# A change to a kernel

A Trainium2 kernel in raw Bass. Each change is traced through the code before it is run; then its result is given, and at the end why.

## The inputs

From the reference program:

~~~python
D_MODEL = 1024
BATCH = 1
SEQ = 256
DEPTH = 1
D_MIX = D_MODEL
RWKV_WIDTH = D_MIX // 2
RWKV_HEAD_DIM = 64
RWKV_HEADS = RWKV_WIDTH // RWKV_HEAD_DIM
DECAY_LORA = 64
ICLR_LORA = 64
GATE_LORA = 128
GLA_V_WIDTH = D_MIX - RWKV_WIDTH
GLA_HEADS = 4
GLA_DV = GLA_V_WIDTH // GLA_HEADS
GLA_DK = GLA_DV // 2
GLA_K_WIDTH = GLA_HEADS * GLA_DK
GLA_GATE_LORA = 16
GLA_TAU = 16.0
GLA_CHUNK = 16
N_GROUPS = 4
EXPERTS_PER_GROUP = 8
N_EXPERTS = N_GROUPS * EXPERTS_PER_GROUP
TOP_K = 2
D_EXPERT = 512
MOE_BLOCK = 128
RMS_EPS = 1e-6
RWKV_GN_EPS = 64e-5
RWKV_SPLITS = (RWKV_WIDTH, RWKV_WIDTH, RWKV_WIDTH, DECAY_LORA, DECAY_LORA, ICLR_LORA, ICLR_LORA, GATE_LORA)
GLA_SPLITS = (GLA_K_WIDTH, GLA_K_WIDTH, GLA_V_WIDTH, GLA_GATE_LORA, GLA_GATE_LORA, GLA_V_WIDTH)
RWKV_COLS = sum(RWKV_SPLITS)
D_IN_PROJ = RWKV_COLS + sum(GLA_SPLITS)
DEPTH_2 = 2
GRID_W = 64
CTX_LEN = 256
HEAD_DIM = 64
A_HEADS = 8
A_KV_HEADS = 2
A_GROUP = A_HEADS // A_KV_HEADS
B_HEADS = 4
C_GROUPS = 4
def setup_inputs(seed=0):
    out = dict(first_inputs(seed))
    for name, value in second_inputs(seed + 1).items():
        if name != "x":
            out[name + "_2"] = value
    return out
def setup_inputs(seed=0):
    import zlib
    import numpy as np
    out = dict(_drawn_inputs(seed))
    spreads = {}
    factors = {'rw_w2_f': 2.878,
     'rw_w2_b': 5.372,
     'rw_a0_b': 3.223,
     'rw_k_k': 2.775,
     'rw_ln_b': 8.0,
     'moe_b_coarse': 5.755,
     'moe_b_fine': 4.007,
     'norm_g_2': 2.901,
     'qk_g_2': 8.0,
     'diff_lam_2': 5.869,
     'diff_subln_g_2': 6.459}
    for name, (base, spread) in spreads.items():
        noise = np.random.default_rng([zlib.crc32(name.encode()), seed]).standard_normal(out[name].shape)
        drawn = base * np.exp(spread * noise) if base else spread * noise
        out[name] = jnp.asarray(drawn.astype(out[name].dtype))
    for name, factor in factors.items():
        out[name] = (out[name] * factor).astype(out[name].dtype)
    return out
~~~

## The kernel

This version passes the check below. Parts that the changes do not touch are left out, as marked.

~~~python
from contextlib import ExitStack
import math
import numpy as np
import concourse.bass as bass
from concourse import mybir
F32 = mybir.dt.float32
F32R = mybir.dt.float32r
BF16 = mybir.dt.bfloat16
U16 = mybir.dt.uint16
ACT = mybir.ActivationFunctionType
ALU = mybir.AluOpType
AX_X = mybir.AxisListType.X
P = 128
D = 1024
KT = D // P
TX = 256
T2 = 2 * TX
RW = 512
NCH = RW // P
HD = 64
NG = 4
EPG = 8
NE = NG * EPG
DE = 512
DFF = 2816
NMOD = 9
RMS_EPS = 1e-6
GN_EPS = 64e-5
KAPPA = math.exp(-0.5)
TAU = 16.0
SLAB = 2048
NSLOT = 9
FB = 256
FT = FB // P
S_WIN = 0
N_WIN = 14
S_ADA = S_WIN + N_WIN
N_ADA = 2 * NMOD * D // FB
S_WOUT = S_ADA + N_ADA
S_MOE = S_WOUT + 4
B_MOE = NE * DE // FB
S_LAYER = S_MOE + 3 * B_MOE
B_FFN = DFF // FB
L_FFN0 = 0
L_WIN = 3 * B_FFN
L_MERGE = L_WIN + 11
L_WOUT = L_MERGE + 18
L_FFN1 = L_WOUT + 4
N_LAYER = L_FFN1 + 3 * B_FFN
NSLABS = S_LAYER + 2 * N_LAYER
SMALL = [("ln1", 8), ("mu", 15), ("w0", 8), ("a0", 8), ("kk", 4), ("ka", 4), ("rk", 4), ("lnw", 4),
         ("lnb", 4), ("gb", 4), ("gn", 4), ("ln2", 8), ("lnf", 8), ("rb", 36), ("ng", 48), ("qkg", 8),
         ("sub", 2), ("lam", 8), ("bada", 144), ("c", 16), ("eps", 3)]
MIXP = [("router", 288), ("w2", 512), ("a2", 512), ("g2", 512), ("gw2", 256)]
ATTC = [("cs", 1024), ("c128", 128), ("s128", 128), ("cos", 256), ("sin", 256)]
KEEPC = [("ident", 128), ("o1024", 128), ("o128", 128), ("bo64", 128), ("rot", 128)]
MASKC = [("mask4", 1024), ("level", 1792), ("reset", 1024)]
ADA_KK, ADA_PREP, ADA_MAT, ADA_GLA, ADA_GMAT = 4, 12, 1, 8, 2
def places(layout):
    at, out = 0, {}
    for name, n in layout:
        out[name] = (at, n)
        at += n
    return out, at
def build(nc, slabs, xT, ctxT, small, mixp, attc, keepc, maskc, out):
    SM, NSM = places(SMALL)
    MP, NMP = places(MIXP)
    CA, NCA = places(ATTC)
    CK, NCK = places(KEEPC)
    CM, NCM = places(MASKC)
    ctx = ExitStack()
    with ctx:
        def sb(name, n):
            return ctx.enter_context(nc.sbuf_tensor(name, [P, n], F32))
# ... lines 75 to 88 left out
        def over(name, base, first, n):
            return nc.alloc_sbuf_tensor_at(name, [P, n], F32R, offset=base + 4 * first)
# ... lines 91 to 94 left out
        W_WHI = KT * T2 + 3 * 2 * FT * T2
        whi = over("whi", wk_at, W_WHI, 3 * SLAB)
        W_FS = W_WHI + 3 * SLAB
        bank = [ctx.enter_context(nc.psum_tensor(f"bank{i}", [P, 512], F32)) for i in range(8)]
        def v3(t, off, a, b):
            return t[:, off:off + a * b].rearrange("p (a b) -> p a b", b=b)
        def v4(t, off, a, b, c):
            return t[:, off:off + a * b * c].rearrange("p (a b c) -> p a b c", b=b, c=c)
        def v5(t, off, a, b, c, d):
            return t[:, off:off + a * b * c * d].rearrange("p (a b c d) -> p a b c d", b=b, c=c, d=d)
        XT = v3(xt_, 0, KT, T2)
        HT = v3(ht_, 0, KT, T2)
        AC = v3(ac_, 0, KT, T2)
        MOD = v4(mods, 0, 2, 72, 2)
        IDENT = keep[:, CK["ident"][0]:CK["ident"][0] + P]
        O1024 = keep[:, CK["o1024"][0]:CK["o1024"][0] + P]
        O128 = keep[:, CK["o128"][0]:CK["o128"][0] + P]
        BO64 = keep[:, CK["bo64"][0]:CK["bo64"][0] + P]
        ROT = keep[:, CK["rot"][0]:CK["rot"][0] + P]
        def pc(name, i=0, n=1):
            o = SM[name][0] + i
            return par[:, o:o + n]
        def b3(b, a=None):
            return bank[b][:, :].rearrange("p (a b) -> p a b", a=a)
        def mp(name):
            return wk[:, MP[name][0]:MP[name][0] + MP[name][1]]
        W_P = NMP
        PT_ = v3(wk, W_P, 20, TX)
        W_KK = W_P + 20 * TX
        KK = v3(wk, W_KK, 4, TX)
        W_KR = W_KK + 1024
        KR = v5(wk, W_KR, 4, 2, 2, P)
        W_BT = W_KR + 2048
        BT = v3(wk, W_BT, 4, TX)
        W_KH = W_BT + 1024
        KH = v3(wk, W_KH, 4, TX)
        W_VT = W_KH + 1024
        VT = v3(wk, W_VT, 2, RW)
        W_Y = W_VT + 1024
        YT = v3(wk, W_Y, 4, TX)
        W_KDS = W_Y + 1024
        KDS = v3(wk, W_KDS, 4, TX)
        W_TAIL = W_KDS + 1024
        W1 = wk[:, W_TAIL:W_TAIL + 512]
        SA = wk[:, W_TAIL + 512:W_TAIL + 1024]
        ST = v3(wk, W_TAIL + 1024, 4, HD)
        BTK = wk[:, W_TAIL + 1280:W_TAIL + 1792]
        KHK = wk[:, W_TAIL + 1792:W_TAIL + 2304]
        MT = v3(ac_, 0, 8, 512)
        TI = [v3(ht_, 512 * g, 4, P) for g in range(2)]
        TTI = [v3(ht_, 1024 + 512 * g, 4, P) for g in range(2)]
        X1 = [v3(ht_, 2048 + 512 * g, 4, P) for g in range(2)]
        AO = [v3(ht_, 3072 + 512 * g, 4, P) for g in range(2)]
        SG_, C_, CI_, CX_ = (v3(ac_, 1024 * i, 4, TX) for i in range(4))
        E2_ = v3(ht_, 0, 4, TX)
        CR = tiny[:, 0:4]
        OMKA = tiny[:, 4:8]
        NCST = NCM // 2
        cbf = cst[:, 0:NCST].bitcast(BF16)
        MASK4 = cbf[:, CM["mask4"][0]:CM["mask4"][0] + 1024].rearrange("p (d n) -> p d n", d=2)
        LEVEL = cbf[:, CM["level"][0]:CM["level"][0] + 1792].rearrange("p (d l n) -> p d l n", d=2, l=7)
        RESET = cbf[:, CM["reset"][0]:CM["reset"][0] + 1024]
        def p_tile(i):
            return PT_[:, i, :] if i < 20 else XT[:, i - 20, TX:T2]
        GV = XT[:, 0:4, TX:T2]
        GOG = XT[:, 4:8, TX:T2]
        U_, AB_, GC_, GCI_ = (v3(ac_, 1024 * i, 4, TX) for i in range(4))
        GE1, GE3 = (v3(ht_, 1024 * i, 4, TX) for i in range(2))
        QH = v3(wk, W_KR, 4, TX)
        KG = v3(wk, W_KR + 1024, 4, TX)
        DT = v5(wk, W_BT, 2, 2, 4, P)
        OT = v3(wk, W_VT, 4, TX)
        VG = v3(wk, W_TAIL, 2, 512)
        KGT = v4(wk, W_TAIL + 1024, 2, 2, P)
        STG = v4(wk, W_TAIL + 1536, 2, 2, P)
        CRG = tiny[:, 8:12]
        CEN, SQM, RSM, TB = (v3(ac_, 1024 * i, 4, TX) for i in range(4))
        MIX = v3(ht_, 0, 8, TX)
        SIL = v3(ht_, 2048, 4, TX)
        RSG = v3(ht_, 3072, 4, TX)
        W_R = 8192
        LG = v3(wk, W_R, 2, 36)
        RT = [v3(wk, W_R + 128 + 64 * i, 2, NE) for i in range(8)]
        RC = [v3(wk, W_R + 700 + 8 * i, 2, NG) for i in range(4)]
        R1 = [wk[:, W_R + 760 + 2 * i:W_R + 762 + 2 * i] for i in range(8)]
        COMB = v3(rs, 0, 2, NE)
        HHI = v3(hhi, 0, KT, T2)
        HLO = v3(hlo, 0, KT, T2)
        FHI = [v3(fhl, 2 * FT * T2 * i, FT, T2) for i in range(3)]
        FLO = [v3(fhl, 2 * FT * T2 * i + FT * T2, FT, T2) for i in range(3)]
        FS = [wk[:, W_FS + T2 * i:W_FS + T2 * (i + 1)] for i in range(2)]
        CBS = [wk[:, W_FS + 2 * T2 + TX * i:W_FS + 2 * T2 + TX * (i + 1)] for i in range(3)]
        DG = v3(wk, W_FS + 2 * T2 + 3 * TX, 2, P)
        QK = v3(wk, 0, 13, T2)
        VA = v3(wk, 6656, 4, P)
        VB = v3(wk, 7168, 4, 512)
        UC = v3(wk, 9216, 4, 512)
        YC = v3(wk, 11264, 4, T2)
        SQ = [wk[:, 13312 + 512 * i:13824 + 512 * i] for i in range(2)]
        RQ = [wk[:, 14336 + 512 * i:14848 + 512 * i] for i in range(2)]
        RTMP = [wk[:, 15360 + TX * i:15360 + TX * (i + 1)] for i in range(2)]
        FTM = [wk[:, 16128 + 512 * i:16640 + 512 * i] for i in range(2)]
        PR = [[ac_[:, 1024 * q + 512 * m:1024 * q + 512 * m + 512] for m in range(2)] for q in range(2)]
        PTR = [[v3(ac_, 2048 + 1024 * q + 512 * m, 4, P) for m in range(2)] for q in range(2)]
        GS = [QK[:, 9 + i, :] for i in range(2)]
        GTMP = [QK[:, 11 + i, :] for i in range(2)]
        ca = {n: cst[:, o:o + k] for n, (o, k) in CA.items()}
        CS = ca["cs"].rearrange("p (a b) -> p a b", a=2)
        AMOD = v3(tiny, 16, 8, 2)
        GMOD = v3(tiny, 32, 8, 2)
        NM = tiny[:, 48:52]
        RSUM = tiny[:, 52:56]
        RREC = tiny[:, 56:60]
        LAMV = tiny[:, 60:64]
        LAME = tiny[:, 64:66]
        NLAM = tiny[:, 66:67]
        SUBS = tiny[:, 68:69]
        CSIL = v3(tiny, 72, 8, 2)
        SROW = [wk[:, W_TAIL - 0 + 2304 - 0 + 256 * i:W_TAIL + 2304 + 256 * (i + 1)] for i in range(2)]
        sems = {}
        def sem(name):
            return sems[name]
        for name in (
# ... lines 218 to 223 left out
            sems[name] = ctx.enter_context(nc.semaphore("s_" + name))
        for g in range(2):
            for name in ("ao", "x1", "x1c", "tb", "tu"):
                sems[f"{name}{g}"] = ctx.enter_context(nc.semaphore(f"s_{name}{g}"))
        ld = [ctx.enter_context(nc.semaphore(f"s_slab{i}")) for i in range(NSLOT)]
        def slab(n):
            return ring[:, (n % NSLOT) * SLAB:(n % NSLOT + 1) * SLAB]
        def whi_of(rel):
            return whi[:, (rel % 3) * SLAB:(rel % 3 + 1) * SLAB]
        def wlo_of(n):
            return wlo[:, (n % NSLOT) * SLAB:(n % NSLOT + 1) * SLAB]
        def slab_wait(eng, n, i=None, turns=0):
            value = 16 * (n // NSLOT + 1)
            eng.wait_ge(ld[n % NSLOT], value if i is None else i * (16 * turns) + value)
        def at(base, i, step):
            return base if i is None else i * step + base
        def wait_at(eng, s, base, i=None, step=0):
            if i is None:
                if base > 0:
                    eng.wait_ge(s, base)
            else:
                assert base > 0
                eng.wait_ge(s, i * step + base)
        PH = []
        pairs = drains = splits = 0
        for which in range(5):
            T = [TX, T2, T2, T2, TX][which]
# ... lines 251 to 259 left out
            splits += 3 * nb
        def gate_slab(b):
            return max(3 * b - 1, 0)
        def down_slab(ph, b):
            return 3 * b + 4 if b < ph["nb"] - 1 else 3 * b + 2
        def ffn_walk(ph, loop, step):
            pre, un, turns = ph["pre"], ph["unroll"], ph["turns"]
            for b in range(pre):
                step(b, None)
            with loop(0, turns) as i:
                for b in range(pre, pre + un):
                    step(b, i)
            for b in range(pre + un * turns, ph["nb"]):
                step(b, None)
        def jobs(l):
            nq = T2 // P if l == 0 else TX // P
            return [(k, j, q) for k in "ab" for j in range(4) for q in range(nq)]
        def qk_tiles(l):
            tq = T2 if l == 0 else TX
            return ([(j, j // 2, j % 2, tq, 0) for j in range(4)] + [(4, 2, 0, T2, 1)]
                    + [(5 + j, 3 + j // 2, j % 2, tq, 2) for j in range(4)]
                    + [(9 + j, 5 + j // 2, j % 2, T2, 3) for j in range(4)])
# ... lines 282 to 323 left out
        def _(pe):
            owed = [0]
            def used(n):
                owed[0] += n
            def group(o, pairs, signal=None):
                last = None
                for k, (a, b) in enumerate(pairs):
                    last = pe.matmul(o, a, b, start=k == 0, stop=k == len(pairs) - 1)
                    if k == 0 and owed[0] and len(pairs) > 1:
                        last.then_inc(sem("slab_used"), owed[0])
                        owed[0] = 0
                if signal is not None:
                    last.then_inc(sem(signal), 1)
            def norm(n, T):
                for j in range(KT):
                    pe.wait_ge(sem("sq"), KT * n + j + 1)
                    mm = pe.matmul(bank[7][:, 0:T], O1024, AC[:, j, 0:T], start=j == 0, stop=j == KT - 1)
                mm.then_inc(sem("ss"), 1)
            def w8(n, half):
                s = slab(n).rearrange("p (k c) -> p k c", k=KT)
                return [s[:, k, half * P:(half + 1) * P] for k in range(KT)]
            ada_n = [0]
            def ada_t(n):
                pe.wait_ge(sem("adr"), n + 1)
                for h in range(2):
                    t = pe.transpose(bank[6 + n % 2][:, 256 + 2 * h:258 + 2 * h],
                                     SROW[n % 2][0:2, h * P:(h + 1) * P], IDENT[0:2, 0:2])
                t.then_inc(sem("adt"), 1)
# ... lines 352 to 526 left out
            for j in range(4):
                mm = pe.matmul(b3(j // 2, 2)[:, j % 2, :], BO64, YT[:, j, :], start=True, stop=True)
            mm.then_inc(sem("ym"), 1)
            pe.wait_ge(sem("ysq"), 1)
            for j in range(4):
                mm = pe.matmul(b3(2 + j // 2, 2)[:, j % 2, :], BO64, SQM[:, j, :], start=True, stop=True)
            mm.then_inc(sem("yv"), 1)
            pe.wait_ge(sem("ybon"), 1)
            for j in range(4):
                mm = pe.matmul(b3(j // 2, 2)[:, j % 2, :], BO64, TB[:, j, :], start=True, stop=True)
            mm.then_inc(sem("ybc2"), 1)
            for j in range(4):
                mm = pe.matmul(b3(4 + j // 2, 2)[:, j % 2, :], mp("g2")[:, j * P:(j + 1) * P], p_tile(14),
                               start=True, stop=True)
            mm.then_inc(sem("yg"), 1)
            pe.wait_ge(sem("gsq"), 1)
            for j in range(4):
                mm = pe.matmul(b3(2 + j // 2, 2)[:, j % 2, :], O128, SQM[:, j, :], start=True, stop=True)
            mm.then_inc(sem("gss"), 1)
            ada(N_ADA - ada_n[0])
            pe.wait_ge(sem("mixr"), 1)
            for n in range(4):
                slab_wait(pe, S_WOUT + n)
                for half in range(2):
                    group(b3(n, 2)[:, half, :], [(w, MIX[:, k, :]) for k, w in enumerate(w8(S_WOUT + n, half))],
                          "wo" if half else None)
                used(1)
# ... lines 554 to 556 left out
            for tt in range(2):
                group(bank[tt][:, 0:36], [(HT[:, k, tt * P:(tt + 1) * P], router[:, k, :]) for k in range(KT)],
                      "lg" if tt else None)
            pe.wait_ge(sem("rout2"), 1)
            def ffn(ph):
                T, s0, q0, m0, w0, nd = ph["T"], ph["s0"], ph["q0"], ph["m0"], ph["w0"], ph["nd"]
                un = ph["unroll"]
                nbk = 2 if ph["moe"] else 4
                def expert(e, i):
                    wait_at(pe, sem("dg"), e + 1, i, un // 2)
                    if i is not None or e:
                        wait_at(pe, sem("cb"), e, i, un // 2)
                    for tt in range(2):
                        mm = pe.matmul(bank[6][:, tt * P:(tt + 1) * P], O1024, DG[:, tt, :], start=True, stop=True)
                    mm.then_inc(sem("cbm"), 1)
                def halves(rel, k, c0, parts):
                    c = slice(c0, c0 + P)
                    return (whi_of(rel).rearrange("p (k c) -> p k c", k=parts)[:, k, c],
                            wlo_of(s0 + rel).rearrange("p (k c) -> p k c", k=parts)[:, k, c])
                def first_layer(b, i, rel, bank0, read, signal):
                    wait_at(pe, sem("wlo"), w0 + rel + 1, i, 3 * un)
                    for ft in range(FT):
                        wait_at(pe, sem(read), q0 + 2 * b + ft - 1, i, 2 * un)
                        pairs3 = []
                        for k in range(KT):
                            hi, lo = halves(rel, k, ft * P, KT)
                            pairs3 += [(hi, HHI[:, k, 0:T]), (hi, HLO[:, k, 0:T]), (lo, HHI[:, k, 0:T])]
                        group(bank[bank0 + ft][:, 0:T], pairs3, signal)
                    used(1)
                def down(b, i):
                    rel = down_slab(ph, b)
                    wait_at(pe, sem("wlo"), w0 + rel + 1, i, 3 * un)
                    wait_at(pe, sem("av"), q0 + 2 * b + 2, i, 2 * un)
                    per = KT // nd
                    for m in range(nd):
                        if b * nd + m >= nbk or i is not None:
                            wait_at(pe, sem("ad"), m0 + b * nd + m - nbk + 1, i, un * nd)
                        for j in range(m * per, (m + 1) * per):
                            pairs3 = []
                            for k in range(FT):
                                hi, lo = halves(rel, k, j * P, FT)
                                fh, fl = FHI[b % 3][:, k, 0:T], FLO[b % 3][:, k, 0:T]
                                pairs3 += [(hi, fh), (hi, fl), (lo, fh)]
                            group(bank[4 + m % nbk][:, (j % per) * T:(j % per + 1) * T], pairs3,
                                  "dd" if j % per == per - 1 else None)
                    used(1)
                def step(b, i):
                    if ph["moe"] and b % 2 == 0:
                        expert(b // 2, i)
                    first_layer(b, i, gate_slab(b), 0, "sl", "gg")
                    first_layer(b, i, gate_slab(b) + 1, 2, "fm", "uu")
                    if b or i is not None:
                        down(b - 1, i)
                pe.wait_ge(sem("hl"), ph["h0"] + KT)
                ffn_walk(ph, pe.Fori, step)
                down(ph["nb"] - 1, None)
            ffn(PH[0])
            norm(2, TX)
            for l in range(2):
# ... lines 616 to 621 left out
                pe.wait_ge(sem("lam"), l + 1)
                pe.matmul(bank[7][:, 0:2], BO64, LAMV[:, 0:2], start=True, stop=True).then_inc(sem("lamd"), 1)
                tiles = qk_tiles(l)
                q0 = 13 * l
                def project(i):
                    t, s, half, T, _ = tiles[i]
                    if half == 0:
                        slab_wait(pe, sl0 + L_WIN + s)
                    if i >= 2:
                        pe.wait_ge(sem("qn"), q0 + i - 1)
                    group(bank[i % 2][:, 0:T], [(w, HT[:, k, 0:T]) for k, w in enumerate(w8(sl0 + L_WIN + s, half))],
                          "qp")
                    if half:
# ... lines 635 to 642 left out
                def square(i):
                    T = tiles[i][3]
                    pe.wait_ge(sem("qs"), q0 + i + 1)
                    pe.matmul(bank[2 + i % 2][:, 0:T], BO64, SQ[i % 2][:, 0:T], start=True, stop=True
                              ).then_inc(sem("qss"), 1)
                def rotate(i):
                    pe.wait_ge(sem("qn"), q0 + i + 1)
                    if i >= 2:
                        pe.wait_ge(sem("qd"), q0 + i - 1)
                    pe.matmul(bank[4 + i % 2][:, 0:TX], ROT, QK[:, tiles[i][0], 0:TX], start=True, stop=True
                              ).then_inc(sem("qr"), 1)
# ... lines 654 to 681 left out
                def four2(n):
                    pe.wait_ge(sem("f1c"), f0 + n + 1)
                    if n >= 2:
                        pe.wait_ge(sem("f2c"), f0 + n - 1)
                    group(bank[2 + n % 2][:, 0:TX], [(ca["c128"], FTM[n % 2][:, 0:TX]),
                                                     (ca["s128"], FTM[n % 2][:, TX:T2])], "f2")
                pe.wait_ge(sem("qd"), q0 + 13)
                for n in range(nu):
                    g, part = n % 4, n // 4
# ... lines 691 to 700 left out
                def scores(n):
                    kind, j, q = js[n]
                    if n >= 2:
                        pe.wait_ge(sem("ex"), 2 * (j0 + n - 1))
                    for m in range(2):
                        lo = 64 * m
                        k0 = 0 if q < 2 else TX
                        qt, kt = (j, 4) if kind == "a" else (5 + j, 9 + j)
                        mm = pe.matmul(bank[2 * (n % 2) + m][:, k0:T2], QK[lo:lo + 64, qt, q * P:(q + 1) * P],
                                       QK[lo:lo + 64, kt, k0:T2], start=True, stop=True)
                        mm.then_inc(sem("sc"), 1)
                tr0 = 48 * l
                def tr_index(n):
                    na = min(n, len(js) // 2)
                    return tr0 + 2 * na + (n - na)
                def turns_of(n):
                    kind, j, q = js[n]
                    pe.wait_ge(sem("pn"), j0 + n + 1)
                    for m in range(2 if kind == "a" else 1):
                        x = tr_index(n) + m
                        if x >= 2:
                            pe.wait_ge(sem("trc"), x - 1)
                        for kt in range(0 if q < 2 else 2, 4):
                            t = pe.transpose(bank[4 + x % 2][:, kt * P:(kt + 1) * P],
                                             PR[n % 2][m][:, kt * P:(kt + 1) * P], IDENT)
                        t.then_inc(sem("tr"), 1)
# ... lines 727 to 789 left out
        def _(act):
            steps = [0]
            def then(ins):
                steps[0] += 1
                ins.then_inc(sem("act_step"), 1)
                act.wait_ge(sem("act_step"), steps[0])
            def split_slab(ph, rel, i=None):
                n, un = ph["s0"] + rel, ph["unroll"]
                slab_wait(act, n, i, 3 * un // NSLOT)
                wait_at(act, sem("slab_used"), n - 2, i, 3 * un)
                act.activation(whi_of(rel), slab(n), ACT.Copy).then_inc(sem("whi"), 1)
            def norm(n, T, ph=None):
                if n == 0:
# ... lines 803 to 823 left out
            def ada(k):
                for n in range(ada_n[0], ada_n[0] + k):
                    act.wait_ge(sem("adm"), n + 1)
                    if n >= 2:
                        act.wait_ge(sem("adt"), n - 1)
                    act.activation(SROW[n % 2][0:2, :], bank[6 + n % 2][0:2, 0:FB], ACT.Copy).then_inc(sem("adr"), 1)
                ada_n[0] += k
            act.wait_ge(sem("consts"), 64)
            norm(0, TX)
            act.activation(CSIL[:, :, :].rearrange("p a b -> p (a b)"), pc("c", 0, 16), ACT.Silu).then_inc(sem("silc"), 1)
            for n in range(N_WIN):
                act.wait_ge(sem("proj"), n + 1)
                o = PT_[:, 2 * n:2 * n + 2, :] if n < 10 else XT[:, 2 * n - 20:2 * n - 18, TX:T2]
                act.activation(o, b3(n % 4, 2), ACT.Copy).then_inc(sem("projc"), 1)
            ada(ADA_KK)
            act.wait_ge(sem("shifted"), 1)
# ... lines 840 to 847 left out
            for d in range(2):
# ... lines 849 to 863 left out
                act.activation(BTK, bank[0][:, :], ACT.Copy)
                act.activation(KHK, bank[1][:, :], ACT.Copy).then_inc(sem("ktrc"), 1)
                for step in range(2):
                    u = 2 * d + step
                    ada(ADA_MAT)
                    for lv in range(1, 7):
                        for g in range(2):
                            act.wait_ge(sem(f"x1{g}"), 7 * u + lv + 1)
                            act.activation(X1[g], b3(3 * g, 4), ACT.Copy).then_inc(sem(f"x1c{g}"), 1)
                        ada(1)
                    act.wait_ge(sem("w1"), u + 1)
# ... lines 875 to 878 left out
                    act.wait_ge(sem("sa"), u + 1)
                    act.activation(SA, bank[1][:, :], ACT.Copy, scale=-1.0).then_inc(sem("sac"), 1)
            act.wait_ge(sem("gu2"), 1)
            then(act.activation(AB_, U_, ACT.Abs))
# ... lines 883 to 896 left out
            act.wait_ge(sem("gtr"), 2)
            act.activation(KGT.rearrange("p a b c -> p (a b c)"), bank[4][:, :], ACT.Copy).then_inc(sem("gtrc"), 1)
            ada(ADA_GMAT)
            for par in range(2):
                act.wait_ge(sem("go"), par + 1)
                for tt in range(2):
                    ins = act.activation(OT[:, par:4:2, tt * P:(tt + 1) * P], b3(par, 4)[:, 2 * tt:2 * tt + 2, :],
                                         ACT.Copy)
                ins.then_inc(sem("goc"), 1)
            act.activation(SIL, GOG, ACT.Silu).then_inc(sem("gsil"), 1)
# ... lines 907 to 922 left out
            def ffn(ph):
                T, q0, un = ph["T"], ph["q0"], ph["unroll"]
                def silu(b, ft, i):
                    q = q0 + 2 * b + ft
                    wait_at(act, sem("gg"), q + 1, i, 2 * un)
                    wait_at(act, sem("av"), q - 1, i, 2 * un)
                    act.activation(FS[ft][:, 0:T], bank[ft][:, 0:T], ACT.Silu).then_inc(sem("sl"), 1)
                def high(b, ft, i):
                    wait_at(act, sem("fm"), q0 + 2 * b + ft + 1, i, 2 * un)
                    act.activation(FHI[b % 3][:, ft, 0:T], FS[ft][:, 0:T], ACT.Copy).then_inc(sem("fh"), 1)
                def step(b, i):
                    if ph["moe"] and b % 2 == 0:
                        e = b // 2
                        wait_at(act, sem("cbm"), e + 1, i, un // 2)
                        act.activation(CBS[e % 3], bank[6][:, 0:TX], ACT.Copy).then_inc(sem("cb"), 1)
                    silu(b, 0, i)
                    silu(b, 1, i)
                    if b < ph["nb"] - 1:
                        split_slab(ph, gate_slab(b + 1), i)
                        split_slab(ph, gate_slab(b + 1) + 1, i)
                    high(b, 0, i)
                    high(b, 1, i)
                    split_slab(ph, down_slab(ph, b), i)
                if ph["moe"]:
                    act.wait_ge(sem("rout2"), 1)
                act.wait_ge(sem("hn"), 16 + ph["hn"])
                for j in range(KT):
                    act.activation(HHI[:, j, 0:T], HT[:, j, 0:T], ACT.Copy).then_inc(sem("hh"), 1)
                ffn_walk(ph, act.Fori, step)
            ffn(PH[0])
            norm(2, TX)
            for l in range(2):
# ... lines 955 to 960 left out
                tiles = qk_tiles(l)
                q0, v0 = 13 * l, 9 * l
                for i in range(14):
                    if i < 13:
                        T = tiles[i][3]
                        act.wait_ge(sem("qp"), q0 + i + 1)
                        wait_at(act, sem("qss"), q0 + i - 1)
                        act.activation(SQ[i % 2][:, 0:T], bank[i % 2][:, 0:T], ACT.Square).then_inc(sem("qs"), 1)
                    if i == 4:
                        act.wait_ge(sem("vt"), v0 + 1)
                        act.activation(VA, b3(6, 4), ACT.Copy).then_inc(sem("vtc"), 1)
                    if i >= 1:
                        T = tiles[i - 1][3]
                        act.wait_ge(sem("qss"), q0 + i)
                        wait_at(act, sem("qn"), q0 + i - 2)
                        act.activation(RQ[(i - 1) % 2][:, 0:T], bank[2 + (i - 1) % 2][:, 0:T], ACT.Sqrt,
                                       bias=pc("eps", 0)).then_inc(sem("qsd"), 1)
                ev = 1
                for dst, nt in ((VB, 4), (UC, tq // P)):
                    for ss in range(2):
                        for tp in range(nt // 2):
                            act.wait_ge(sem("vt"), v0 + ev + 1)
                            act.activation(dst[:, 2 * tp:2 * tp + 2, ss * TX:(ss + 1) * TX], b3(6 + ev % 2, 2), ACT.Copy
                                           ).then_inc(sem("vtc"), 1)
                            ev += 1
                f0 = 8 * l
                for n in range(4 * (tq // TX)):
                    act.wait_ge(sem("f1"), f0 + n + 1)
                    wait_at(act, sem("f2"), f0 + n - 1)
                    act.activation(FTM[n % 2], bank[n % 2][:, :], ACT.Copy).then_inc(sem("f1c"), 1)
                js = jobs(l)
                j0, tr0 = 32 * l, 48 * l
                def tr_index(n):
                    na = min(n, len(js) // 2)
                    return tr0 + 2 * na + (n - na)
                def exps(n):
                    act.wait_ge(sem("nmx"), j0 + n + 1)
                    if n >= 2:
                        act.wait_ge(sem("tr"), tr_index(n - 1))
                    k0 = 0 if js[n][2] < 2 else TX
                    for m in range(2):
                        c = 2 * (n % 2) + m
                        act.activation(PR[n % 2][m][:, k0:T2], bank[c][:, k0:T2], ACT.Exp, bias=NM[:, c:c + 1],
                                       scale=HD ** -0.5, accum_out=RSUM[:, c:c + 1]).then_inc(sem("ex"), 1)
# ... lines 1005 to 1034 left out
        def _(dve):
            steps = [0]
            def then(ins):
                steps[0] += 1
                ins.then_inc(sem("dve_step"), 1)
                dve.wait_ge(sem("dve_step"), steps[0])
            tt_, ts_, stt = dve.tensor_tensor, dve.tensor_scalar, dve.scalar_tensor_tensor
            def split_slab(ph, rel, i=None):
                n, un = ph["s0"] + rel, ph["unroll"]
                wait_at(dve, sem("whi"), ph["w0"] + rel + 1, i, 3 * un)
                slab_wait(dve, n, i, 3 * un // NSLOT)
                tt_(wlo_of(n), slab(n), whi_of(rel).bitcast(F32), ALU.subtract).then_inc(sem("wlo"), 1)
# ... lines 1047 to 1069 left out
            def ada(k):
                ada_due[0] += k
                for n in range(ada_n[0], ada_due[0] - (ada_due[0] < N_ADA)):
                    dve.wait_ge(sem("adt"), n + 1)
                    bias = pc("bada", 2 * n, 2).rearrange("p (a b) -> p a b", b=1)
                    tt_(mods[:, 4 * n:4 * n + 4].rearrange("p (a b) -> p a b", b=2),
                        bank[6 + n % 2][:, 256:260].rearrange("p (a b) -> p a b", b=2),
                        bias.to_broadcast([P, 2, 2]), ALU.add).then_inc(sem("modc"), 1)
                    ada_n[0] += 1
# ... lines 1079 to 1082 left out
            SH = v3(ac_, 0, 15, TX)
# ... lines 1084 to 1106 left out
            def carry(out_, ci, g):
                ci4 = ci.rearrange("p a (t n) -> p a t n", t=2)
                g4 = g.rearrange("p a (t n) -> p a t n", t=2)
                o = out_.rearrange("p (a b) -> p a b", b=1)
                then(tt_(o, ci4[:, :, 0, P - 1:P], g4[:, :, 1, 0:1], ALU.add))
                return tt_(o, o, ci4[:, :, 1, 0:1], ALU.subtract)
# ... lines 1113 to 1238 left out
            def b1(r, n):
                return r.rearrange("p (a b) -> p a b", b=1).to_broadcast([P, 2, n])
            def first(out_, values, best, eq, count):
                n = out_.shape[2]
                then(tt_(eq, values, b1(best, n), ALU.is_equal))
                for tt in range(2):
                    ins = dve.tensor_tensor_scan(count[:, tt, :], RESET[:, 1:1 + n], eq[:, tt, :], 0.0, ALU.mult, ALU.add)
                then(ins)
                then(stt(out_, count, 1.0, eq, ALU.is_equal, ALU.mult))
# ... lines 1248 to 1269 left out
            def spread(e, i, step):
                for tt in range(2):
                    c = tt * NE + e
                    flat = COMB.rearrange("p a b -> p (a b)")
                    w = flat[:, c:c + 1] if i is None else flat[:, bass.ds(i * step + c, 1)]
                    ins = ts_(DG[:, tt, :], IDENT, w, 1024.0, ALU.mult, ALU.mult)
                ins.then_inc(sem("dg"), 1)
            def ffn(ph):
                T, q0, m0, nd, moe = ph["T"], ph["q0"], ph["m0"], ph["nd"], ph["moe"]
                un = ph["unroll"]
                nbk = 2 if moe else 4
                def product(b, ft, i):
                    q = q0 + 2 * b + ft
                    s = FS[ft][:, 0:T]
                    wait_at(dve, sem("sl"), q + 1, i, 2 * un)
                    if moe:
                        tt_(s, s, CBS[b // 2 % 3], ALU.mult).then_inc(sem("moe_s"), 1)
                        wait_at(dve, sem("moe_s"), 2 * b + ft + 1, i, 2 * un)
                    wait_at(dve, sem("uu"), q + 1, i, 2 * un)
                    tt_(s, s, bank[2 + ft][:, 0:T], ALU.mult).then_inc(sem("fm"), 1)
                def low(b, ft, i):
                    q = q0 + 2 * b + ft
                    wait_at(dve, sem("fh"), q + 1, i, 2 * un)
                    tt_(FLO[b % 3][:, ft, 0:T], FS[ft][:, 0:T], FHI[b % 3][:, ft, 0:T].bitcast(F32), ALU.subtract
                        ).then_inc(sem("av"), 1)
                def down(b, i):
                    for m in range(nd):
                        wait_at(dve, sem("dd"), m0 + b * nd + m + 1, i, nd * un)
                        per = KT // nd
                        o = AC[:, m * per:(m + 1) * per, 0:T]
                        s = b3(4 + m % nbk, per)
                        (tt_(o, o, s, ALU.add) if b else dve.tensor_copy(o, s)).then_inc(sem("ad"), 1)
                def step(b, i):
                    if moe and b % 2 == 0:
                        e = b // 2
                        if e < NE - 1:
                            wait_at(dve, sem("cbm"), e + 1, i, un // 2)
                            spread(e + 1, i, un // 2)
                        wait_at(dve, sem("cb"), e + 1, i, un // 2)
                    if b < ph["nb"] - 1:
                        split_slab(ph, gate_slab(b + 1), i)
                    product(b, 0, i)
                    product(b, 1, i)
                    if b < ph["nb"] - 1:
                        split_slab(ph, gate_slab(b + 1) + 1, i)
                    low(b, 0, i)
                    low(b, 1, i)
                    if b or i is not None:
                        down(b - 1, i)
                    split_slab(ph, down_slab(ph, b), i)
                for j in range(KT):
                    dve.wait_ge(sem("hh"), ph["h0"] + j + 1)
                    tt_(HLO[:, j, 0:T], HT[:, j, 0:T], HHI[:, j, 0:T].bitcast(F32), ALU.subtract
                        ).then_inc(sem("hl"), 1)
                if moe:
                    spread(0, None, 0)
                ffn_walk(ph, dve.Fori, step)
                down(ph["nb"] - 1, None)
                dve.wait_ge(sem("ad"), m0 + nd * ph["nb"])
            def add_gated(l, k, T, src, half_):
                for half in range(T // TX):
                    c = slice(half * TX, (half + 1) * TX)
                    for j in range(KT):
                        ins = stt(XT[:, j, c], src[:, j, c], GMOD[:, j, half:half + 1], XT[:, j, c], ALU.mult, ALU.add)
                return ins
# ... lines 1335 to 1338 left out
            for l in range(2):
                tq = T2 if l == 0 else TX
                lam_init = 0.8 - 0.6 * math.exp(-0.3 * l)
                for which, n in ((0, 3 + 3 * l), (1, 4 + 3 * l)):
                    norm(n, T2, PH[1 + 2 * l] if which == 0 else None)
                    if which == 0:
                        ffn(PH[1 + 2 * l])
                        then(ts_(GMOD, MOD[:, l, 16:24, :], 0.5, None, ALU.mult))
                        add_gated(l, 0, T2, AC, True).then_inc(sem("xr"), 1)
                lm = pc("lam", 4 * l, 4).rearrange("p (a b) -> p a b", b=2)
                tt_(LAMV[:, 0:2].rearrange("p (a b) -> p a b", b=1), lm[:, :, 0:1], lm[:, :, 1:2], ALU.mult
# ... lines 1350 to 1354 left out
                tiles = qk_tiles(l)
                q0 = 13 * l
                for i in range(14):
                    if i < 13:
                        t, _, _, T, row = tiles[i]
                        r = RQ[i % 2][:, 0:T]
                        dve.wait_ge(sem("qsd"), q0 + i + 1)
                        then(dve.reciprocal(r, r))
                        stt(QK[:, t, 0:T], bank[i % 2][:, 0:T], pc("qkg", 4 * l + row), r, ALU.mult, ALU.mult
                            ).then_inc(sem("qn"), 1)
                    if i:
                        t = tiles[i - 1][0]
                        x = QK[:, t, 0:TX]
                        dve.wait_ge(sem("qr"), q0 + i)
                        tt_(RTMP[i % 2], bank[4 + (i - 1) % 2][:, 0:TX], ca["sin"], ALU.mult)
                        then(tt_(x, x, ca["cos"], ALU.mult))
# ... lines 1371 to 1378 left out
                def maxima(n):
                    k0 = 0 if js[n][2] < 2 else TX
                    for m in range(2):
                        c = 2 * (n % 2) + m
                        dve.wait_ge(sem("sc"), 2 * (j0 + n) + m + 1)
                        ins = dve.tensor_reduce(NM[:, c:c + 1], bank[c][:, k0:T2], AX_X, ALU.max, negate=True)
                    then(ins)
                    c = slice(2 * (n % 2), 2 * (n % 2) + 2)
                    ts_(NM[:, c], NM[:, c], HD ** -0.5, None, ALU.mult).then_inc(sem("nmx"), 1)
# ... lines 1388 to 1401 left out
                def result(n):
                    kind, j, q = js[n]
                    dve.wait_ge(sem("pv"), j0 + n + 1)
                    dve.tensor_copy(QK[:, j if kind == "a" else 5 + j, q * P:(q + 1) * P], bank[6 + n % 2][:, 0:P]
                                    ).then_inc(sem("pvc"), 1)
# ... lines 1407 to 1439 left out
                then(ts_(GMOD, MOD[:, l, 64:72, :], 0.5, None, ALU.mult))
                add_gated(l, 2, tq, AC, True).then_inc(sem("xr"), 1)
def _cols(w, c0, n):
    out = np.zeros((P, KT, FB), np.float32)
    out[:, :, 0:n] = w[:, c0:c0 + n].reshape(KT, P, n).transpose(1, 0, 2)
    return out.reshape(P, SLAB)
def _rows(w, r0):
    return w[r0:r0 + FB].reshape(FT, P, D).transpose(1, 0, 2).reshape(P, SLAB)
def _chan(v):
    v = np.asarray(v, np.float32)
    return v.reshape(-1, P).T
def _masks():
    s, t = np.meshgrid(np.arange(P), np.arange(P), indexing="ij")
    strict, incl = (s < t) * 1.0, (s <= t) * 1.0
    mask4 = np.stack([np.concatenate([m[0], m[1], m[0], m[1]], 1) for m in ((strict, incl), (strict.T, incl.T))], 1)
    level = []
    for lv in range(7):
        same = (s >> (lv + 1)) == (t >> (lv + 1))
        level.append(same & ((s >> lv) % 2 == 0) & ((t >> lv) % 2 == 1))
    level = np.stack([np.stack([m * 1.0 for m in level], 1), np.stack([m.T * 1.0 for m in level], 1)], 1)
    reset = np.ones((P, 1024))
    reset[:, ::P] = 0
    return np.concatenate([mask4.reshape(P, -1), level.reshape(P, -1), reset], 1).astype(np.uint16) * np.uint16(0x3f80)
def _kept():
    eye = np.eye(P)
    block = np.kron(np.eye(2), np.ones((HD, HD))) / HD
    rot = np.zeros((P, P))
    for h in range(2):
        for i in range(32):
            a, b = 64 * h + i, 64 * h + 32 + i
            rot[b, a] = -1.0
            rot[a, b] = 1.0
    return np.concatenate([eye, np.full((P, P), 1 / D), np.full((P, P), 1 / P), block, rot], 1).astype(np.float32)
def _attention_consts():
# ... lines 1474 to 1484 left out
    col = np.tile(np.arange(grid_w, dtype=np.float32), rows)
    ang = np.concatenate([row[:, None] * inv, col[:, None] * inv], -1)
    cos, sin = (np.tile(f(ang).T, (4, 1)) for f in (np.cos, np.sin))
    return np.concatenate([cs, np.cos(b) * norm, -np.sin(b) * norm, cos, sin], 1).astype(np.float32)
def _slabs(g):
# ... lines 1490 to 1503 left out
    for n in range(4):
        out[S_WOUT + n] = _cols(g["w_out"][0], n * FB, FB)
    def block_slabs(at, nb, b, gate, up, down):
        first = at + max(3 * b - 1, 0)
        out[first], out[first + 1] = gate, up
        out[at + 3 * b + (4 if b < nb - 1 else 2)] = down
# ... lines 1510 to 1538 left out
def _small(g):
    SM, n = places(SMALL)
    out = np.zeros((P, n), np.float32)
    def put(name, v):
        o, k = SM[name]
        out[:, o:o + k] = v
# ... lines 1545 to 1554 left out
    put("rb", np.tile(np.concatenate([g["moe_b_coarse"][0], g["moe_b_fine"][0]])[None], (P, 1)))
    put("ng", _chan(g["norm_g_2"]))
    put("qkg", np.tile(g["qk_g_2"].reshape(8, HD).T, (2, 1)))
    put("sub", g["diff_subln_g_2"].T)
    put("lam", np.tile(g["diff_lam_2"].reshape(8, HD).T, (2, 1)))
# ... lines 1560 to 1580 left out
def _turned(x):
    return np.ascontiguousarray(x[0].reshape(TX, KT, P).transpose(2, 1, 0))
def kernel(**inputs):
# ... lines 1584 to 1591 left out
    args = [nc.dram_tensor(n, a.shape, mybir.dt.from_np(a.dtype), kind="ExternalInput").ap() for n, a in arrays.items()]
    args.append(nc.dram_tensor("out", (P, KT, TX), F32, kind="ExternalOutput").ap())
# ... lines 1594 to 1598 left out
~~~

## The check

Each version is built for the chip and then run in the instruction-level simulator with its race detector on. The run must end, and the outputs must be finite and agree with the reference within bounds. A version can fail by a data race, a semaphore race, a deadlock, NaN or inf, wrong values, a read of memory that it has not written, or a refusal by the build. The simulator fills memory that was never written with NaN and refuses most reads of bytes that still belong to an earlier tile. The race detector takes semaphore waits and drains, with what follows from them, as order. Queue order serves between TensorE's matmuls and transposes, except in the row-tile case below; on another engine it does not order a compute instruction's write after an earlier compute instruction's read, whatever the distance. It also counts as data races, when nothing orders them, two engines on one PSUM bank and 32-partition quadrant, reads included; two matmuls from different row tiles of one tiling mode into one bank and quadrant; and two Pool instructions in which different Q7 cores both read or both write the same 16 partitions, the cores being counted from each operand's start partition. A wait on an engine's compute instruction covers its earlier compute instructions. Most reads of SBUF or PSUM bytes last written under another tensor's name are refused, padding included.

## Change 1, to the kernel above

~~~diff
--- before.py
+++ after.py
@@ -561,13 +561,11 @@
             def ffn(ph):
                 T, s0, q0, m0, w0, nd = ph["T"], ph["s0"], ph["q0"], ph["m0"], ph["w0"], ph["nd"]
                 un = ph["unroll"]
-                nbk = 2 if ph["moe"] else 4
                 def expert(e, i):
                     wait_at(pe, sem("dg"), e + 1, i, un // 2)
-                    if i is not None or e:
-                        wait_at(pe, sem("cb"), e, i, un // 2)
+                    wait_at(pe, sem("fm"), q0 + 4 * e, i, 2 * un)
                     for tt in range(2):
-                        mm = pe.matmul(bank[6][:, tt * P:(tt + 1) * P], O1024, DG[:, tt, :], start=True, stop=True)
+                        mm = pe.matmul(bank[3][:, TX + tt * P:TX + (tt + 1) * P], O1024, DG[:, tt, :], start=True, stop=True)
                     mm.then_inc(sem("cbm"), 1)
                 def halves(rel, k, c0, parts):
                     c = slice(c0, c0 + P)
@@ -577,6 +575,8 @@
                     wait_at(pe, sem("wlo"), w0 + rel + 1, i, 3 * un)
                     for ft in range(FT):
                         wait_at(pe, sem(read), q0 + 2 * b + ft - 1, i, 2 * un)
+                        if ph["moe"] and b % 2 == 0 and bank0 + ft == 3:
+                            wait_at(pe, sem("cb"), b // 2 + 1, i, un // 2)
                         pairs3 = []
                         for k in range(KT):
                             hi, lo = halves(rel, k, ft * P, KT)
@@ -589,15 +589,15 @@
                     wait_at(pe, sem("av"), q0 + 2 * b + 2, i, 2 * un)
                     per = KT // nd
                     for m in range(nd):
-                        if b * nd + m >= nbk or i is not None:
-                            wait_at(pe, sem("ad"), m0 + b * nd + m - nbk + 1, i, un * nd)
+                        if b * nd + m >= 4 or i is not None:
+                            wait_at(pe, sem("ad"), m0 + b * nd + m - 4 + 1, i, un * nd)
                         for j in range(m * per, (m + 1) * per):
                             pairs3 = []
                             for k in range(FT):
                                 hi, lo = halves(rel, k, j * P, FT)
                                 fh, fl = FHI[b % 3][:, k, 0:T], FLO[b % 3][:, k, 0:T]
                                 pairs3 += [(hi, fh), (hi, fl), (lo, fh)]
-                            group(bank[4 + m % nbk][:, (j % per) * T:(j % per + 1) * T], pairs3,
+                            group(bank[4 + m % 4][:, (j % per) * T:(j % per + 1) * T], pairs3,
                                   "dd" if j % per == per - 1 else None)
                     used(1)
                 def step(b, i):
@@ -934,14 +934,15 @@
                     if ph["moe"] and b % 2 == 0:
                         e = b // 2
                         wait_at(act, sem("cbm"), e + 1, i, un // 2)
-                        act.activation(CBS[e % 3], bank[6][:, 0:TX], ACT.Copy).then_inc(sem("cb"), 1)
+                        act.activation(CBS[e % 3], bank[3][:, TX:T2], ACT.Copy).then_inc(sem("cb"), 1)
                     silu(b, 0, i)
                     silu(b, 1, i)
                     if b < ph["nb"] - 1:
                         split_slab(ph, gate_slab(b + 1), i)
-                        split_slab(ph, gate_slab(b + 1) + 1, i)
                     high(b, 0, i)
                     high(b, 1, i)
+                    if b < ph["nb"] - 1:
+                        split_slab(ph, gate_slab(b + 1) + 1, i)
                     split_slab(ph, down_slab(ph, b), i)
                 if ph["moe"]:
                     act.wait_ge(sem("rout2"), 1)
@@ -1277,7 +1278,6 @@
             def ffn(ph):
                 T, q0, m0, nd, moe = ph["T"], ph["q0"], ph["m0"], ph["nd"], ph["moe"]
                 un = ph["unroll"]
-                nbk = 2 if moe else 4
                 def product(b, ft, i):
                     q = q0 + 2 * b + ft
                     s = FS[ft][:, 0:T]
@@ -1297,25 +1297,25 @@
                         wait_at(dve, sem("dd"), m0 + b * nd + m + 1, i, nd * un)
                         per = KT // nd
                         o = AC[:, m * per:(m + 1) * per, 0:T]
-                        s = b3(4 + m % nbk, per)
+                        s = b3(4 + m % 4, per)
                         (tt_(o, o, s, ALU.add) if b else dve.tensor_copy(o, s)).then_inc(sem("ad"), 1)
                 def step(b, i):
+                    if b < ph["nb"] - 1:
+                        split_slab(ph, gate_slab(b + 1), i)
                     if moe and b % 2 == 0:
                         e = b // 2
                         if e < NE - 1:
                             wait_at(dve, sem("cbm"), e + 1, i, un // 2)
                             spread(e + 1, i, un // 2)
                         wait_at(dve, sem("cb"), e + 1, i, un // 2)
-                    if b < ph["nb"] - 1:
-                        split_slab(ph, gate_slab(b + 1), i)
                     product(b, 0, i)
                     product(b, 1, i)
-                    if b < ph["nb"] - 1:
-                        split_slab(ph, gate_slab(b + 1) + 1, i)
                     low(b, 0, i)
                     low(b, 1, i)
                     if b or i is not None:
                         down(b - 1, i)
+                    if b < ph["nb"] - 1:
+                        split_slab(ph, gate_slab(b + 1) + 1, i)
                     split_slab(ph, down_slab(ph, b), i)
                 for j in range(KT):
                     dve.wait_ge(sem("hh"), ph["h0"] + j + 1)
~~~

### Trace

1. Hunks in order.
- PE `expert`: `nbk` removed; the `cb` wait becomes `fm >= q0 + 4*e`; the output moves from `bank[6][:, 0:256]` to `bank[3][:, 256:512]`.
- PE `first_layer`: new wait `cb >= b//2 + 1` before the bank 3 group of even MoE blocks.
- PE `down`: bank `4 + m % 4`, `ad` lag 4.
- ACT `step`: the `CBS` copy reads `bank[3][:, TX:T2]`; the up-slab split moves after the `high` calls.
- DVE: `nbk` removed; `down` reads `b3(4 + m % 4, per)`.
- DVE `step`: the gate split moves before `spread`; the up split moves after `down`.

2. Constants. MoE has T = 256 and `B_MOE` = 64 blocks. The lines setting `nd`, `pre`, `unroll` and `q0` are left out. `per*T` = 512 from `b3(.., per)` gives per = 2, nd = 4 at T = 256, and per = 1, nd = 8 at T = 512. Values below take PH[0] with q0 = m0 = w0 = 0. Dense phases already had `nbk` = 4.

3. Is the split order still the order that `whi` and `wlo` count? Block b splits rel `gate_slab(b+1)` = 3b+2, then 3b+3, then `down_slab` = 3b+4, on both engines. b = 0 gives 2, 3, 4; b = 30 gives 92, 93, 94; b = 63 gives only 191. The order is still ascending, so `w0 + rel + 1` still names the right instruction.

4. Bank 3: expert write against DVE reads. `product(b, 1)` reads `bank[3][:, 0:T]` and raises `fm` to 2b+2. Expert e runs at b = 2e and needs block 2e-1 finished: `fm` = 4e, the value of the new wait. For e = 1 it is 4, for e = 31 it is 124, and the loop step `2*un` matches two increments per block. For e = 0 no wait is issued. PE has passed `rout2` and `hl >= h0 + KT`, which follows DVE's HLO work, which follows ACT's HHI copies. Earlier DVE and ACT reads of bank 3 are covered by that chain. The next DVE read, `product(2e, 1)`, sits behind `wait_at(dve, sem("cb"), e + 1)` and `uu`.

5. Bank 3: expert write against the previous ACT copy, since the `cb` wait was removed. ACT's copy e-1 raises `cb` to e. DVE waits for `cb >= e` in step 2e-2, before the products that bring `fm` to 4e. So `fm >= 4e` implies copy e-1 has completed. PE also waited for `cb >= e` itself, at the bank 3 group of block 2e-2.

6. Bank 3: ACT copy against PE's up group. The Trainium skill, "PSUM — Partial Sum Buffer", says disjoint columns of one bank and quadrant still collide, so columns 0:256 against 256:512 give no protection. In block 2e the new wait `cb >= e+1` precedes the group into bank 3. The group of block 2e-1 precedes the expert matmuls on PE, and the copy waits for `cbm >= e+1`. The group of block 2e+1 comes after that same `cb` wait. DVE's read in `product(2e-1, 1)` is before `fm` = 4e, hence before `cbm` = e+1 and the copy. All pairs are ordered.

7. Written-bits. Each expert matmul has `start=True, stop=True`, which clears bits and leaves data. No group is open in bank 3 at that time, because expert precedes `first_layer` in `step`. Both halves tt = 0, 1 are written before the copy reads columns 256:512. The output is 128 fp32 columns inside one bank, which is legal.

8. Down banks 4 to 7 in MoE. With nd = 4, group (b, m) has index 4b+m and bank 4+m. The previous user of that bank is index 4b+m-4, whose DVE read raises `ad` to 4b+m-3, the value waited for. b = 0 has no wait; (1, 0) waits for 1; (63, 3) waits for 252. DVE reads the same bank after `dd >= 4b+m+1`. Banks 6 and 7 are new in this phase. Their earlier users are `ada` (finished by `ada(N_ADA - ada_n[0])`) and `norm` on bank 7. The first down waits for `av >= 2`, so it follows all earlier DVE work and ACT work up to `high(0, 1)`. Afterwards `norm(2, TX)` writes bank 7 after `sq`. The lines of ACT's `norm` that raise `sq` are left out. AC is both the accumulator of `down` and the operand `norm` reads, so `sq` has a printed data need to follow DVE's final `ad` wait.

9. `DG` and `CBS`. `spread(e+1)` still waits for `cbm >= e+1`. Copy e overwrites `CBS[e % 3]`, last read by the products of blocks 2e-6 and 2e-5, which `cbm` = e+1 covers through `fm` = 4e.

10. Deadlock: when does `slab_used` rise? `used(1)` is paid by the first matmul of the next group. PE consumes G(b) = 3b-1, U(b) = 3b, D(b-1) = 3b+1. ACT's split of rel r needs rel r-3 released.
- rel 3b+2 needs G(b), released at the first U(b) matmul.
- rel 3b+3 needs U(b), released at the first D(b-1) matmul.
- rel 3b+4 needs D(b-1), released at the first G(b+1) matmul.

11. DVE's gate split now comes first in step b. It needs ACT's split 3b+2, hence `silu(b, 0..1)` and the first U(b) matmul. That matmul needs `wlo` for rel 3b, now done late in DVE step b-1, and `fm >= 2b-1`, also from step b-1. G(b) needs rel 3b-1 from the start of step b-1. For even b, expert e needs `dg >= e+1`, from step 2e-2, and `fm >= 4e`, from step 2e-1. `silu` needs `av >= 2b+ft-1`, from step b-1. Nothing needs DVE's step b, so this place has no cycle.

12. DVE's up split now follows `down(b-1)`. PE's D(b-1) needs rel 3b+1 (end of DVE step b-1), `av >= 2b`, and `ad` lag 4. In dense phases with nd = 8, groups m = 4..7 wait on DVE's `down(b-1)` m = 0..3. DVE reaches those after `low(b, ·)`, which needs ACT's `high(b, ·)`. These now come before ACT's split 3b+3 and need only `fm` from the products. DVE's split 3b+3 then needs ACT's, released by the first D(b-1) matmul, already issued. Split 3b+4 needs the first G(b+1) matmul, which needs rel 3b+2, `sl`, and for odd b `fm >= 2b+2`, all earlier on DVE. The new PE wait on `cb` needs only ACT's first instruction of step 2e, behind split 3(b-1)+4. That split needs the first G(b) matmul, which precedes the new wait on PE.

13. Ends of the walk. At b = 0: rels 0 and 1 come from `norm`. Split 2 waits for s0 releases, paid at the latest at the first G(0) matmul. Split 3 needs G(0), split 4 needs U(0), paid at the first G(1) matmul, which needs rel 2 and `sl >= 1`. At b = 63: split 191 needs G(63) = 188, paid at U(63). PE's final `down(63)` then gets `wlo` = 192.

14. `whi` reuse. ACT's write of `whi_of(r)` must follow DVE's read for r-3. The release of r-3 follows PE's `wlo >= w0 + r - 2` wait, so moving the splits leaves this ordered. `FS` and `FHI` keep their `fm`, `fh` and `av` waits. Every count per block is unchanged, so no wait value becomes ambiguous.

15. Weighing. No step reached a fault. The riskiest new access is the expert result sharing bank 3 with the up projection among PE, ACT and DVE. It is closed by `wait_at(pe, sem("fm"), q0 + 4 * e, ...)` and `wait_at(pe, sem("cb"), b // 2 + 1, ...)`. The remaining risk is the hand-over of banks 3, 6 and 7 at the phase edges, which depends partly on unprinted lines. The version is expected to pass.

Verdict before the run: it passes the check (chance of passing: 85 in 100).

### Result

The version passed the check.

## Why change 1 passed

A near version failed with a data race:

~~~text
PsumBankConflict: PSUM bank conflict (core 0): PE WRITE(bank3) and the earlier Activation READ(bank3) both use PSUM bank 3, partitions 0-31, and nothing orders them: the earlier instruction is Activation instruction #233 and engine PE is only synchronized with Activation instructions through #232.
Prior Instruction I-12943 : ACT Activation wait:S[s_cbm]>=1 out=[dt.float32@wk_set+17408:[[18432, 128], [1, 256]]] in=[dt.float32@bank3_set+256:[[512, 128], [1, 256]], 0, 1, 0] func=ActivationFunctionType.Copy  update:S[s_cb]++1
[cut]
~~~

From that version to this one:

~~~diff
--- before.py
+++ after.py
@@ -564,6 +564,5 @@
                 def expert(e, i):
                     wait_at(pe, sem("dg"), e + 1, i, un // 2)
-                    if i is not None or e:
-                        wait_at(pe, sem("cb"), e, i, un // 2)
+                    wait_at(pe, sem("fm"), q0 + 4 * e, i, 2 * un)
                     for tt in range(2):
                         mm = pe.matmul(bank[3][:, TX + tt * P:TX + (tt + 1) * P], O1024, DG[:, tt, :], start=True, stop=True)
@@ -577,4 +576,6 @@
                     for ft in range(FT):
                         wait_at(pe, sem(read), q0 + 2 * b + ft - 1, i, 2 * un)
+                        if ph["moe"] and b % 2 == 0 and bank0 + ft == 3:
+                            wait_at(pe, sem("cb"), b // 2 + 1, i, un // 2)
                         pairs3 = []
                         for k in range(KT):
~~~

The change moves the expert result into `bank[3][:, TX:T2]`, the bank whose columns 0:256 take the second up-projection group (`bank0 + ft == 3`). The rule that decides the case comes from the Trainium skill, "PSUM — Partial Sum Buffer", and the message applies it: two engines on one bank and 32-partition quadrant collide even at disjoint columns.

The near version's message pairs ACT's copy with `wait:S[s_cbm]>=1`, reading `bank3_set+256` (expert 0), with a later PE write to bank 3. The message is cut before it names that write, but the code leaves only the bank 3 up group of block 0: block 1 follows PE's wait `sl >= q0 + 1`, which covers the copy, and expert 1 waited for `cb >= 1` in that version. Its other waits do not cover the copy: the `fm` value is q0 + 0, and the `wlo` count for rel 1 concerns a slab split before the walk. The line `wait_at(pe, sem("cb"), b // 2 + 1, i, un // 2)` holds that group until the copy has completed. In the original kernel the copy read `bank[6]`, which no up group writes.

The first hunk orders a different pair: the expert write against DVE's read of bank 3 in `product(2e-1, 1)`, through `fm >= q0 + 4 * e`. No run of a version lacking only that wait is shown. The simulator pass settles nothing about the chip.

The trace in hindsight. Step 6 decided it: it named the disjoint-column collision on bank 3 and the new `cb >= e+1` wait, the absence of which produced the near version's conflict. Step 8's "Banks 6 and 7 are new in this phase" holds only for `down`, since bank 6 held the expert result before the change. Step 2 assumed q0 = m0 = w0 = 0 and inferred `nd` = 4 and 8 from the bank width. Steps 4 (e = 0), 8 and 13 rested on left-out lines of `norm` and the phase setup. The pass settles, for the checker, the doubt in step 15 about handing over banks 3, 6 and 7 at the phase edges, and shows no deadlock from the reordered splits.

To carry over. When a matmul result is moved into spare columns of a PSUM bank already in use, list every engine that touches that bank and find a semaphore wait for each pair in both directions, including the next matmul group against the new reader. Disjoint columns in the same quadrant give no separation.
